# A change to a kernel

A Trainium2 kernel in raw Bass. Each change is traced through the code before it is run; then its result is given, and at the end why.

## The inputs

From the reference program:

~~~python
D_MODEL = 1024
BATCH = 1
SEQ = 256
DEPTH = 2
CHUNK = 64
N_A_LAYERS = DEPTH // 2
N_B_LAYERS = DEPTH - N_A_LAYERS
MIX_WIDTH = D_MODEL
MEM_TOKENS = 256
MEM_HEADS = 4
MEM_WIDTH = D_MODEL // 4
MEM_HEAD_DIM = MEM_WIDTH // MEM_HEADS
A_WIDTH = MIX_WIDTH - MEM_WIDTH
A_HEADS = 4
A_HEAD_DIM = A_WIDTH // A_HEADS
A_CONV = 4
B_HEAD_DIM = 64
B_HEADS = A_WIDTH // B_HEAD_DIM
B_WIDTH = B_HEADS * B_HEAD_DIM
BAND_CHUNKS = 9
BAND = BAND_CHUNKS * CHUNK
KV_PAD = BAND - CHUNK
MAX_REL = 128
REL_SIZE = MAX_REL + CHUNK
D_FF = ((8 * D_MODEL // 3 + 127) // 128) * 128
FFN_CONV = 3
A_IN = 4 * A_WIDTH + 2 * A_HEADS + MEM_WIDTH
B_IN = B_WIDTH + MEM_WIDTH
EPS = 1e-6
GRID_W = 64
CTX_LEN = 256
NA_HEADS = 8
NA_HEAD_DIM = 64
NA_WIDTH = NA_HEADS * NA_HEAD_DIM
NA_KH = 8
NA_KW = 16
HG_HEADS = 4
HG_KEY_DIM = 128
HG_VAL_DIM = 128
HG_KEY = HG_HEADS * HG_KEY_DIM
HG_VAL = HG_HEADS * HG_VAL_DIM
HG_CHUNK = 32
D_FF_2 = 2816
CONV_W = 3
N_EVEN = (DEPTH + 1) // 2
N_ODD = DEPTH // 2
def setup_inputs(seed=0):
    out = dict(first_inputs(seed))
    for name, value in second_inputs(seed + 1).items():
        if name != "x":
            out[name + "_2"] = value
    return out
def setup_inputs(seed=0):
    import zlib
    import numpy as np
    out = dict(_drawn_inputs(seed))
    spreads = {}
    factors = {'a_conv_b': 6.293,
     'ffn_conv_b': 3.687,
     'norm_mix_w_2': 4.556,
     'norm_ffn_w_2': 5.873,
     'na_rpb_2': 8.0,
     'hg_lb_logits_2': 8.0,
     'hg_norm_w_2': 8.0,
     'od_conv_b_2': 64.0,
     'ffn_conv_b_2': 8.0,
     'final_norm_w_2': 8.228}
    for name, (base, spread) in spreads.items():
        noise = np.random.default_rng([zlib.crc32(name.encode()), seed]).standard_normal(out[name].shape)
        drawn = base * np.exp(spread * noise) if base else spread * noise
        out[name] = __import__('jax').numpy.asarray(drawn.astype(out[name].dtype))
    for name, factor in factors.items():
        out[name] = (out[name] * factor).astype(out[name].dtype)
    return out
~~~

## The kernel

This version passes the check below. Parts that the changes do not touch are left out, as marked.

~~~python
import concourse.bass as bass
from concourse import mybir
from contextlib import ExitStack
FP = mybir.dt.float32
FR = mybir.dt.float32r
U32 = mybir.dt.uint32
ACT = mybir.ActivationFunctionType
ALU = mybir.AluOpType
AXX = mybir.AxisListType.X
P = 128
D = 1024
KB = D // P
T = 256
# ... lines 14 to 63 left out
    jobs, unit, number, banked, last, ada, seen, split = {}, 0, 0, 0, [], {}, 0, [0]
# ... lines 65 to 77 left out
        jobs[name] = out
# ... lines 79 to 83 left out
B_BEGUN = {n: (6, 7, 0, 1, 2, 3, 4) for n in range(2)}
# ... lines 85 to 125 left out
def build(nc, io, out):
    JN = JOBS
    with ExitStack() as ctx:
# ... lines 129 to 146 left out
        ones = sb("ones", [P, P])
# ... lines 148 to 150 left out
        var = sb("var", [P, T])
# ... lines 152 to 180 left out
        sq = area(arena_floats - KB * T, KB, T)
# ... lines 182 to 213 left out
        rs2 = area(12544, T)
# ... lines 215 to 237 left out
        def vc(name, c=0, n=1):
            at = VECS[name][0] + c
            return vec[:, at:at + n]
# ... lines 241 to 248 left out
        Dn = [psum(f"D{i}") for i in range(4)]
        M0 = psum("M0")
        N0 = psum("N0")
# ... lines 252 to 280 left out
        FB = {0: [L[0], L[1], Dn[2], Dn[3]], 1: [N0, Dn[1], L[0], L[1]], 2: [L[0], L[1], N0, L[0]]}
        def ffn_bank(i, r):
            return FB[i if isinstance(i, int) and i < 2 else 2][r]
        NARROW = ([Dn[0], Dn[1]], [Dn[2][:, 0:T], Dn[2][:, T:512]], [N0[:, 0:T], Dn[3][:, 0:T]])
        WIDE = ([Dn[0], Dn[1], L[0], L[1]], [Dn[2][:], Dn[3][:]], [N0[:, 0:T], m_rows])
        ld = {n: sem(f"ld_{n}") for n in ("x", "vec", "con", "gate", "ctx", "band", "nbias", "hcons")}
        raw_full = [sem(f"raw_full{i}") for i in range(RING)]
        ld_mem = [sem(f"ld_mem{i}") for i in range(4)]
        ld_first = [sem(f"ld_first{i}") for i in range(3)]
        raw_used = [sem(f"raw_used{i}") for i in range(RING)]
        unit_hi = sem("unit_hi")
        job_done, job_evac = sem("job_done"), sem("job_evac")
# ... lines 293 to 299 stand in the diff
            "ml_post", "ml_rv", "ml_rs", "ml_h", "mix_hi_done", "mix_lo_done", "ffn_half", "ffn_low", "ffn_free", "ffn_y", "ffn_h", "ffn_act", "hdh_done", "hdl_done", "down_done",
            "at_sc", "at_max", "at_exp", "at_nrm", "at_tp", "at_pt", "at_o", "hgf_sig", "hgq_silu",
            "lb_in", "lb_exp", "hg_fg", "hg_g", "hg_b", "hg_bd", "hg_e", "hg_kd", "hg_vb", "hg_att", "hg_kdt",
            "hg_am", "hg_u", "hg_st", "hg_o", "hg_sq", "hg_ss", "hg_rv", "hg_rs", "hg_h", "od_h")}
        MIX = {"memA": 2, "ml": 4, "memB": 6, "B": 12, "hg": 16, "na": 20, "od": 24}
# ... lines 305 to 319 left out
        def _(sp):
# ... lines 321 to 327 left out
            sp.dma_start(gw[:], io["gate"]).then_inc(ld["gate"], 16)
# ... lines 329 to 338 left out
            for k in range(KB):
                sp.wait_ge(R["t_done"], KB * N_FINAL + k + 1)
# ... lines 341 to 343 left out
        def _(gp):
            nc.gpsimd.memset(ones[:], 1.0).then_inc(R["ones_set"], 1)
            nc.gpsimd.memset(sc[:], 0.0).then_inc(R["sc_clear"], 1)
# ... lines 347 to 354 left out
            gp.wait_ge(R["rs_done"], 4)
# ... lines 356 to 360 left out
            gp.wait_ge(R["mix_lo_done"], MIX["hg"])
            gp.dma_start(nbias, io["nax"]).then_inc(ld["nbias"], 16)
        @block.scalar
        def _(act):
            A = nc.scalar
            made, stats, applied, copied = [0], [0], [0], [0]
# ... lines 367 to 371 left out
            def rows_out():
                name, j = MODS[copied[0]]
                if copied[0] % 4 == 3:
                    act.wait_ge(*used(j.unit))
                    if copied[0] > 3:
                        act.wait_ge(R["ada_turned"], copied[0] // 4)
                    A.activation(ada_row[:], m_rows, ACT.Copy).then_inc(R["ada_out"], 1)
# ... lines 379 to 384 left out
            def jobs(name, after=None):
                for n, j in enumerate(JOBS[name]):
                    upto(ahead(j.unit))
                    if after:
                        if LAST[j.unit] == j.number + 1:
                            upto(ahead(j.unit) + 1)
                        act.wait_ge(job_evac, j.banked + 1)
                        after(n, j)
            def square(src, i):
                A.activation(sq[:, 2 * i:2 * i + 2, :], src[:, 2 * i:2 * i + 2, :], ACT.Square) \
                    .then_inc(R["sq_done"], 1)
            def root(dst=rs[:]):
                stats[0] += 1
                act.wait_ge(R["rv_done"], stats[0])
                A.activation(dst, var[:], ACT.Sqrt).then_inc(R["rs_done"], 1)
            def stat(src, ready):
                for i in range(4):
                    act.wait_ge(*ready(i))
                    square(src, i)
                root()
            def apply(shift=None, col=0, before=None):
# ... lines 406 to 409 left out
                for k in range(KB):
                    act.wait_ge(R["t_done"], base + k + 1)
# ... lines 412 to 479 left out
            def ffn(name, f, func):
# ... lines 481 to 495 left out
                def gate(i):
# ... lines 497 to 545 left out
            for i in range(4):
                b2, c = slice(2 * i, 2 * i + 2), slice(512 * i, 512 * i + 512)
                act.wait_ge(ld_mem[i], 16)
                A.activation(h_hi[:, b2, T:512], t[:, b2, :], ACT.Copy).then_inc(R["ctx_hi"], 1)
# ... lines 550 to 553 left out
                A.activation(whi[0][:, c], raw[0][:, c], ACT.Copy).then_inc(R["piece_hi"] if i < 3 else unit_hi, 1)
# ... lines 555 to 569 left out
            def first_silu():
                act.wait_ge(ld["vec"], 16)
                act.wait_ge(R["sc_clear"], 1)
                A.activation(sc[:, :, 6:8], vc("cc", 0, 16).rearrange("p (k n) -> p k n", n=2), ACT.Silu) \
                    .then_inc(R["cc_ready"], 1)
# ... lines 575 to 623 left out
                A.activation(mix_hi[:, 3 * i:3 * i + 3, :], m_hm[:, 3 * i:3 * i + 3, :], ACT.Copy) \
                    .then_inc(R["mix_hi_done"], 1)
            upto(JOBS["a_out"][0].unit)
            act.wait_ge(ld["ctx"], 16)
            for i in range(4):
                square(t, i)
            jobs("mv1")
            root(rs2)
            def a_rows(n, j):
                square(x, n)
                rows_hi(lambda k: vc("ffn_g", k), n)
            jobs("a_out", a_rows)
            upto(JOBS["ffn0"][2].unit)
            root()
            ffn("ffn0", 0, ACT.Silu)
            for i in range(4):
                act.wait_ge(R["x_ready"], i + 1)
                square(x, i)
                rows_hi(lambda k: vc("kv_g", k), i)
            for i in range(4):
                rows_hi(lambda k: vc("mix_g", KB + k), i, T)
            upto(JOBS["kv_v0"][0].unit)
            root()
            jobs("kv_k0")
# ... lines 648 to 650 left out
            def ctx_hi(k):
# ... lines 652 to 655 left out
            attention(T_B, len(T_A), 2, NARROW, BESIDE_B, extra={23 + k: (lambda k=k: ctx_hi(k)) for k in range(KB)})
            upto(JOBS["b_out"][2].unit)
            def b_rows(n, j):
                square(x, n)
                rows_hi(lambda k: vc("ffn_g", KB + k), n)
                upto(JOBS["b_out"][3].unit)
            jobs("b_out", b_rows)
            upto(JOBS["ffn1"][2].unit)
            root()
            ffn("ffn1", 1, ACT.Silu)
            for i in range(4):
                act.wait_ge(R["x_ready"], 4 + i + 1)
                square(x, i)
                for c in (2 * i, 2 * i + 1):
                    A.activation(sg[:, c, :], x[:, c, :], ACT.Square, scale=vc("fin_g", c)).then_inc(R["sg_done"], 1)
            root()
# ... lines 672 to 676 left out
            A.activation(rs2, v1, ACT.Sqrt, scale=EPS).then_inc(R["rs1_done"], 1)
# ... lines 678 to 686 left out
            for e in range(2 * HGH + 2):
# ... lines 688 to 730 left out
                if e >= 2 and e % 2 == 0:
                    h = e // 2 - 1
                    act.wait_ge(R["hg_o"], e)
                    A.activation(hf[1][:, h, 0:T], N0[:, 0:T], ACT.Copy).then_inc(R["hg_sq"], 1)
                    A.activation(hf[0][:, h, 0:T], N0[:, 0:T], ACT.Square).then_inc(R["hg_sq"], 1)
                if 1 < e <= 2 * HGH:
                    rows_out()
                if e >= 3 and e % 2 == 1:
                    h = (e - 3) // 2
                    act.wait_ge(R["hg_rv"], h + 1)
                    A.activation(rs[:], var[:], ACT.Sqrt).then_inc(R["hg_rs"], 1)
# ... lines 742 to 749 left out
            root()
            act.wait_ge(R["mod_ready"], 2)
            apply(lambda k: mod[:, 0, 24 + k, 0:1])
            ffn("ffn2", 2, ACT.Gelu)
# ... lines 754 to 758 left out
            root()
# ... lines 760 to 774 left out
            root()
            apply(lambda k: mod[:, 1, 24 + k, 0:1])
            ffn("ffn3", 3, ACT.Gelu)
            stat(x, ffn_parts(3))
# ... lines 779 to 785 stand in the diff
            def sync():
                dve.wait_ge(dve_step, steps[0])
            def lo(v):
                dve.wait_ge(unit_hi, SPLIT[v] + 1)
# ... lines 790 to 792 left out
            def upto(v):
                while made[0] <= min(v, NU - 1):
                    if made[0] not in ADA_UNITS:
                        lo(made[0])
                    made[0] += 1
            def bank(j):
                return L[j.banked % 2]
            def jobs(name, evac, after={}):
                for n, j in enumerate(JOBS[name]):
                    upto(ahead(j.unit))
                    dve.wait_ge(job_done, j.number + 1)
                    evac(n, j, bank(j)).then_inc(job_evac, 1)
                    if n in after:
# ... lines 806 to 811 stand in the diff
                step(V.tensor_scalar(var[:], N0[:, 0:T], 1.0 / dim, EPS, ALU.mult, ALU.add))
                sync()
                V.reciprocal(var[:], var[:]).then_inc(R["rv_done"], 1)
            def apply(g, src=None, dst=None, shift=None, col=0, before=None, to_h=True):
                src = x if src is None else src
                dst = t if dst is None else dst
                dve.wait_ge(R["rs_done"], stats[0])
                if before:
                    dve.wait_ge(job_done, before)
                for k in range(KB + 1):
                    if k < KB:
                        V.scalar_tensor_tensor(dst[:, k, :], src[:, k, :], g(k), rs[:], ALU.mult, ALU.mult) \
                            .then_inc(R["t_done"], 1)
                    if to_h and k:
                        q = k - 1
                        dve.wait_ge(R["h_hi_done"], rounded[0] + q + 1)
                        a, b = h_lo[:, q, col // T, :], h_hi[:, q, col:col + T].bitcast(FP)
                        if shift is None:
# ... lines 830 to 833 left out
                applied[0] += 1
                if to_h:
                    rounded[0] += KB
            def rows_lo(g, i, col=0):
                for c in (2 * i, 2 * i + 1):
                    dve.wait_ge(R["h_hi_done"], rounded[0] + c + 1)
                    V.scalar_tensor_tensor(h_lo[:, c, col // T, :], x[:, c, :], g(c), h_hi[:, c, col:col + T].bitcast(FP),
                                           ALU.mult, ALU.subtract).then_inc(R["h_lo_done"], 1)
                if i == 3:
                    rounded[0] += KB
# ... lines 844 to 858 left out
            def attention(tl, t0, g0, mixbase, banks, beside={}, evac=None, after={}):
# ... lines 860 to 862 left out
                for s in range(pairs + 2):
                    fillers = [(i, *beside.get(i, (None, None))) for i in (2 * s, 2 * s + 1)]
                    if s < pairs:
                        for i in (2 * s, 2 * s + 1):
# ... lines 867 to 869 left out
                            if a["bias"] is None:
# ... lines 871 to 897 left out
                    for i, kind, j in fillers:
                        if kind == 1:
                            dve.wait_ge(job_done, j.number + 1)
                            evac[j](bank(j)).then_inc(job_evac, 1)
                        if i in after:
                            after[i]()
                    if 0 <= s - 2 < pairs and s % 2:
                        gg = (s - 2) // 2
                        m = tl[4 * gg]["mix"]
# ... lines 907 to 913 stand in the diff
                    rows_lo(g, n)
                def evac(n, j, b):
                    if gate is None:
                        dst = x[:, 2 * n:2 * n + 2, :]
                        return V.tensor_tensor(dst, dst, pair(b[:]), ALU.add)
# ... lines 919 to 925 stand in the diff
                u0 = JOBS[name][-1].unit - 3 * NI + 1
                d0 = SPLIT[JOBS[name][0].unit]
                at = VECS["ffn_conv"][0] + 8 * NI * f
# ... lines 929 to 968 left out
                    V.tensor_tensor(f_h, f_h, f_s, ALU.mult).then_inc(R["ffn_h"], 1)
                def hidden(i, h_=hd_hi[:], l_=hd_lo[:]):
                    dve.wait_ge(R["hdh_done"], i + (f * NI + 1))
# ... lines 972 to 978 stand in the diff
                multiply(0)
                hidden(0)
                upto(u0 + 4)
# ... lines 982 to 986 left out
                n0 = steps[0]
                per = 5 if scaled else 7
                with dve.Fori(2, NI - 1) as i:
                    steps[0] = (i - 2) * per + n0
# ... lines 991 to 996 left out
                steps[0] = n0 + per * (NI - 3)
                made[0] = u0 + 3 * (NI - 1) + 1
# ... lines 999 to 1007 left out
                for n in range(4):
# ... lines 1009 to 1012 left out
                    if gate is None:
# ... lines 1014 to 1018 left out
                        if g is not None and n:
                            dve.wait_ge(R["x_ready"], 4 * f + n)
                            rows_lo(g, n - 1)
                    else:
                        for c in range(2):
                            dst = x[:, 2 * n + c, :]
                            ins = V.scalar_tensor_tensor(dst, Dn[n][:, c * T:c * T + T], gate(2 * n + c), dst,
# ... lines 1026 to 1031 left out
                if g is not None:
# ... lines 1033 to 1035 left out
            for i in range(4):
                b2, c = slice(2 * i, 2 * i + 2), slice(512 * i, 512 * i + 512)
                dve.wait_ge(R["ctx_hi"], i + 1)
                V.tensor_tensor(h_lo[:, b2, 1, :], t[:, b2, :], h_hi[:, b2, T:512].bitcast(FP), ALU.subtract) \
                    .then_inc(R["ctx_lo"], 1)
                if i < 3:
                    dve.wait_ge(R["piece_hi"], i + 1)
                else:
                    dve.wait_ge(unit_hi, 1)
                V.tensor_tensor(wlo[0][:, c], raw[0][:, c], whi[0][:, c].bitcast(FP), ALU.subtract) \
                    .then_inc(R["piece_lo"] if i < 3 else raw_used[0], 1)
            made[0] = 1
            V.memset(m_rows, 0.0).then_inc(R["rows_clear"], 1)
# ... lines 1049 to 1055 stand in the diff
            jobs("mv0", to_mkv(0, 1))
            def qk_conv(n, j, b):
                if n >= 2:
                    dve.wait_ge(R["q_silu"], n - 1)
# ... lines 1060 to 1069 left out
            def gate_rows():
                dve.wait_ge(R["gate_T"], 1)
                bias = vc("gate_b", 0, 2)[0:4].unsqueeze(2).to_broadcast([4, 2, T])
# ... lines 1073 to 1076 left out
            def gate_scans():
# ... lines 1078 to 1081 left out
                step(V.tensor_tensor_scan(g4[3], ones[0:4, 0:1].to_broadcast([4, T]), g4[1], 0.0, ALU.mult, ALU.add))
# ... lines 1083 to 1090 left out
            def gate_columns():
# ... lines 1092 to 1096 left out
                V.memset(m_rows, 0.0).then_inc(R["rows_clear"], 1)
# ... lines 1098 to 1120 left out
            def numerator(h):
# ... lines 1122 to 1132 left out
                step(V.scalar_tensor_tensor(ao[:, full, :], Dn[2][:, 0:T], vc("a_head", full), ao[:, full, :],
                                            ALU.mult, ALU.mult))
                step(V.scalar_tensor_tensor(ao[hp, half, :], Dn[2][hp, T:512], vc("a_head", half)[hp],
                                            ao[hp, half, :], ALU.mult, ALU.mult))
            def variance(h):
                dve.wait_ge(R["ml_ss"], h + 1)
                sync()
                V.scalar_tensor_tensor(m_v[:, h, :], N0[:, 0:T], 1.0 / MD, m_d2, ALU.mult, ALU.add) \
# ... lines 1141 to 1166 left out
            for i in range(2):
                b3 = slice(3 * i, 3 * i + 3)
                dve.wait_ge(R["ml_h"], 4 * i + 4)
                dve.wait_ge(R["mix_hi_done"], MIX["memA"] + i + 1)
                V.tensor_tensor(mix_lo[:, b3, :], m_hm[:, b3, :], mix_hi[:, b3, :].bitcast(FP), ALU.subtract) \
                    .then_inc(R["mix_lo_done"], 1)
            def modulation(layer, c0, c1, ready, gains, fin=None):
                dve.wait_ge(R["ada_turned"], 6 * layer + c1 // 8)
                bias = vc("ada_b", 48 * layer + c0, c1 - c0).unsqueeze(2).to_broadcast([P, c1 - c0, 2])
                step(V.tensor_tensor(mod[:, layer, c0:c1, :], m_cols[:, 48 * layer + c0:48 * layer + c1, :], bias, ALU.add))
                sync()
                for slot, blk, c, name, at in gains:
                    step(V.scalar_tensor_tensor(gain[:, slot, :], mod[:, layer, blk:blk + KB, c], 1.0,
                                                vc(name, at, KB), ALU.add, ALU.mult))
                sync()
                if fin is not None:
                    step(V.tensor_tensor(gain[:, fin, :], gain[:, fin, :], vc("fin_g", 0, KB), ALU.mult))
                    sync()
                V.tensor_copy(mod_mark[:], ones[:, 0:1]).then_inc(R["mod_ready"], 1)
# ... lines 1186 to 1199 stand in the diff
            def store_v(n):
                def run(b):
                    step(V.tensor_scalar(bv[:, 0, 256 * n:256 * n + 256], b[:, 0:T], rs_col[:, 0:1], None, ALU.mult))
# ... lines 1203 to 1207 left out
            jobs("kv_k0", lambda n, j, b: store_k(0)(b))
# ... lines 1209 to 1218 left out
            lg = vc("hg_lb", 0, 16).rearrange("p (l d h) -> p l d h", l=2, d=2)
# ... lines 1220 to 1223 left out
            def ctx_rows(k):
                if k >= 2:
                    c = k - 2
                    dve.wait_ge(R["h_hi_done"], rounded[0] + c + 1)
                    V.scalar_tensor_tensor(h_lo[:, c, 1, :], ctx_t[c % 2], mod[:, 0, c, 1:2],
                                           h_hi[:, c, T:512].bitcast(FP), ALU.add, ALU.subtract).then_inc(R["h_lo_done"], 1)
                    dve.wait_ge(R["h_lo_done"], rounded[0] + c + 1)
                if k < KB:
                    dve.wait_ge(ld["ctx"], 32)
                    dve.wait_ge(R["rs_done"], 2)
                    V.scalar_tensor_tensor(ctx_t[k % 2], ctxx[:, k, :], gain[:, 0, k:k + 1], rs2, ALU.mult, ALU.mult) \
                        .then_inc(R["ctx_t"], 1)
                if k == KB + 1:
                    rounded[0] += KB
            between = {22 + k: (lambda k=k: ctx_rows(k)) for k in range(KB + 2)}
            between[5] = lambda: dve.wait_ge(ld["band"], 16)
            attention(T_B, len(T_A), 2, MIX["ml"], NARROW, BESIDE_B, stores, between)
            upto(JOBS["b_out"][2].unit)
            residual("b_out", g=lambda k: vc("ffn_g", KB + k))
            ffn("ffn1", 1, CAUSAL3, scaled=False)
# ... lines 1244 to 1251 left out
            dve.wait_ge(R["ss_done"], stats[0] + 1)
            stats[0] += 1
# ... lines 1254 to 1257 left out
            V.reciprocal(var[:], var[:]).then_inc(R["rv_done"], 1)
# ... lines 1259 to 1298 left out
            def decays(e):
                d = e % 2
                dve.wait_ge(R["hg_g"], e + 1)
                order = (lambda ap: ap[:, ::-1]) if d else (lambda ap: ap)
# ... lines 1303 to 1358 left out
            for i in range(1, passes + 3):
# ... lines 1360 to 1381 left out
                if i >= 4 and i % 2 == 0:
                    dve.wait_ge(R["mix_hi_done"], MIX["B"] + h + 1)
                    V.tensor_tensor(mix_lo[:, 4 + h, :], hf[0][:, h, T:512], mix_hi[:, 4 + h, :].bitcast(FP),
                                    ALU.subtract).then_inc(R["mix_lo_done"], 1)
                if i >= 3 and i % 2:
# ... lines 1387 to 1390 left out
                    V.reciprocal(var[:], var[:]).then_inc(R["hg_rv"], 1)
# ... lines 1392 to 1404 left out
            def noise_columns():
                dve.wait_ge(R["ada_turned"], 10)
# ... lines 1407 to 1414 left out
            attention(T_N, len(T_A) + len(T_B), 10, MIX["hg"], WIDE, BESIDE_N,
                      {JOBS["e_nv1"][0]: lambda b: store_nv(3, None, b)})
            residual("e_out", lambda k: mod[:, 0, 16 + k, 0:1])
            stat()
            apply(lambda k: gain[:, 2, k:k + 1], shift=lambda k: mod[:, 0, 24 + k, 0:1])
            ffn("ffn2", 2, CENTRED3, lambda k: mod[:, 0, 40 + k, 0:1])
            stat()
# ... lines 1422 to 1428 left out
            def short_conv(n):
                dve.wait_ge(job_evac, JOBS["o_cu"][2 * n + 1].banked + 1)
                at = VECS["od_conv"][0] + 8 * n
                if n:
                    dve.wait_ge(R["mix_lo_done"], MIX["na"] + n)
# ... lines 1434 to 1437 left out
            def short_lo(n):
                dve.wait_ge(R["mix_hi_done"], MIX["na"] + n + 1)
# ... lines 1440 to 1451 left out
            residual("o_out", lambda k: mod[:, 1, 16 + k, 0:1])
            stat()
            apply(lambda k: gain[:, 4, k:k + 1], shift=lambda k: mod[:, 1, 24 + k, 0:1])
            modulation(1, 40, 48, 5, [])
            ffn("ffn3", 3, CENTRED3, lambda k: mod[:, 1, 40 + k, 0:1])
            stat()
            apply(lambda k: vc("fin_w2", k), to_h=False)
# ... lines 1459 to 1465 stand in the diff
                return ins
            def row_cols(src, k, c, n):
                if src == "mix":
                    return [q[:, k, c:c + n] for q in (mix_hi, mix_lo)]
                return [h_hi[:, k, c:c + n], h_lo[:, k, :, :] if n > T else h_lo[:, k, c // T, c % T:c % T + n]]
            def job(j, first=False, h_base=None, mixed=None, parts=(0, 1), order=range(KB), mid=None, begin=True, end=True,
# ... lines 1472 to 1475 left out
                if 0 in parts and begin:
                    if ready is None:
# ... lines 1478 to 1481 left out
                halves = (0,) if j.kind == "fm2" else parts
                def product(part, k, start, stop):
                    if j.kind in ("fm", "ffn"):
# ... lines 1485 to 1497 left out
                if first:
                    for n, k in enumerate(order):
                        if h_base is not None:
                            pe.wait_ge(R["h_lo_done"], h_base + k + 1)
                        if mixed is not None:
                            pe.wait_ge(R["mix_lo_done"], mixed(k))
                        if ready is not None:
                            ready(k)
                        for part in halves:
                            ins = product(part, k, begin and n == 0 and part == 0, end and n == len(order) - 1)
                        if mid and n == 5:
                            mid()
# ... lines 1510 to 1513 left out
                if 1 in parts and end:
                    ins.then_inc(job_done, 1)
            def jobs(name, fresh=False, after={}, mixed=None, order=range(KB), mid=None, begun={}):
                for n, j in enumerate(JOBS[name]):
                    rest = [k for k in order if k not in begun.get(n, ())]
                    job(j, n in begun or n == 0 and (fresh or mixed is not None), h_in[0] if fresh else None, mixed,
                        order=rest, mid=mid, begin=n not in begun)
                    if n == 0 and fresh:
                        h_in[0] += KB
                    if n in after:
                        after[n]()
            def turn(n):
                pe.wait_ge(R["ada_out"], n + 1)
                for c in range(2):
                    ins = mm(m_cols[:, 8 * n + c:8 * n + 8:2, :], ada_row[:, c * P:c * P + P], cn("fold"), start=True, stop=True)
                ins.then_inc(R["ada_turned"], 1)
            def modulate(n, first=False):
                v, u = MODS[n][1].unit, n % 4
                if u == 0 and not first:
                    turn(n // 4 - 1)
                pe.wait_ge(raw_full[v % RING], 16 * (v // RING + 1))
                for i in range(2):
                    for g in range(4):
                        k = 2 * g + i
                        ins = mm(m_rows[32 * g:32 * g + 8, :], sc[:, k, 6 - 2 * u:14 - 2 * u],
                                 raw[v % RING][:, k * 256:k * 256 + 256], start=i == 0 and u == 0, stop=i == 1 and u == 3)
                ins.then_inc(raw_used[v % RING], 1)
            def sums(i):
                pe.wait_ge(R["sq_done"], 4 * stats[0] + i + 1)
                for k in (2 * i, 2 * i + 1):
                    ins = mm(N0[:, 0:T], ones[:, 0:P], sq[:, k, :], start=k == 0, stop=k == KB - 1)
# ... lines 1545 to 1563 stand in the diff
                if lead:
                    job(beside[0][1], parts=(0,))
                for s in range(pairs + 2):
                    if s < pairs:
                        for i in (2 * s, 2 * s + 1):
# ... lines 1569 to 1573 left out
                            mm(SB_[g % len(SB_)][:, 0:a["w"]], a["q"], a["k"], start=True, stop=True) \
                                .then_inc(R["at_sc"], 1)
                    for i in (2 * s, 2 * s + 1)[lead and s == 0:]:
# ... lines 1577 to 1579 left out
                        elif kind == "part":
                            job(j[0], True, None, mixed, order=j[1], begin=j[2], end=False)
                        elif kind is not None:
                            job(j, parts=(kind,))
                        if i in after:
                            after[i]()
                    if 0 <= s - 2 < pairs:
# ... lines 1587 to 1592 left out
                        for kb in range(last + 1):
                            for c, a in enumerate(two):
                                q0 = a["qb"] * P
                                ins = mm(OB[(g0 + gg) % 2][a["pr"]:a["pr"] + 64, q0:q0 + P], a["v"][kb],
# ... lines 1597 to 1609 left out
            def boundary_sums(i):
                pe.wait_ge(R["sq_done"], 4 * stats[0] + i + 1)
                for k in (2 * i, 2 * i + 1):
                    mm(N0[:, 0:T], ones[:, 0:P], sq[:, k, :], start=k == 0, stop=k == KB - 1, skip_group_check=True)
                pe.wait_ge(R["sg_done"], 2 * i + 2)
                for k in (2 * i, 2 * i + 1):
                    ins = mm(N0[:, T:512], ones[:, 0:P], sg[:, k, :], start=False, stop=k == KB - 1, skip_group_check=True)
                if i == 3:
                    ins.then_inc(R["ss_done"], 1)
                    stats[0] += 1
            def ffn(name, f, mid=None, behind=sums):
# ... lines 1621 to 1623 left out
                def wide(w, bank, part, k):
                    mm(bank[:], w[0][:, k, part * P:part * P + P], h_all[:, k, 0:512],
                       start=k == 0, stop=False, skip_group_check=True)
                def rest(w, bank, part):
                    for k in range(KB):
                        ins = mm(bank[:, T:512], w[1][:, k, part * P:part * P + P], h_hi[:, k, 0:T],
# ... lines 1630 to 1633 left out
                def first_chunk():
# ... lines 1635 to 1637 left out
                    for k in range(KB):
                        pe.wait_ge(R["h_lo_done"], h_in[0] + k + 1)
                        for part in range(2):
                            wide(w, ffn_bank(0, part), part, k)
                        if mid and k == 5:
# ... lines 1643 to 1648 stand in the diff
                    w = weights(slot)
                    for part in range(2):
                        r = 2 * which + part
                        if isinstance(i, int) and i == 1 and part == 0 and which == 0:
                            pe.wait_ge(R["rv_done"], stats[0])
# ... lines 1654 to 1663 left out
                def down(r, i, first=False):
# ... lines 1665 to 1667 left out
                    w = [q[(w0 + r) % RING][:].rearrange("p (k n) -> p k n", n=D) for q in (whi, wlo)]
                    for kt in range(2):
                        for c in range(KB):
                            ins = mm3(Dn[c // 2][:, (c % 2) * T:(c % 2) * T + T],
                                      [q[:, kt, c * P:c * P + P] for q in w],
                                      [q[:, kt, :] for q in (hd_hi, hd_lo)],
                                      first and kt == 0 and c % 2 == 0, False)
                    ins.then_inc(job_done, 1)
                def last_down():
# ... lines 1677 to 1680 left out
                    w = [q[(w0 + r) % RING][:].rearrange("p (k n) -> p k n", n=D) for q in (whi, wlo)]
                    for c in range(KB):
# ... lines 1683 to 1688 left out
                        if c == 5 and behind:
                            behind(0)
# ... lines 1691 to 1696 left out
                down(1, 1, first=True)
# ... lines 1698 to 1706 left out
                if behind:
                    for n in (1, 2, 3):
                        behind(n)
            def first_ready(k):
                pe.wait_ge(R["ctx_lo"], k // 2 + 1)
                if k < 6:
                    pe.wait_ge(R["piece_lo"], k // 2 + 1)
                else:
# ... lines 1715 to 1721 stand in the diff
                pe.wait_ge(R["rows_clear"], 1)
                for i in range(2):
                    for g in range(4):
                        ins = mm(m_rows[32 * g:32 * g + 8, :], gw[:, 2 * g + i, :], t[:, 2 * g + i, :],
                                 start=i == 0, stop=i == 1)
                ins.then_inc(R["gate_parts"], 1)
            def gate_fold():
                pe.wait_ge(R["gate_copy"], 1)
                for which in range(2):
                    ins = mm(M0[0:4, which * T:which * T + T], cn("fold")[:, 4 * which:4 * which + 4], ada_row[:],
                             start=True, stop=True)
                ins.then_inc(R["gate_T"], 1)
            jobs("a_qm", fresh=True, after={0: gate_products})
# ... lines 1735 to 1743 left out
            def scores(h):
# ... lines 1745 to 1747 left out
                mm(Dn[1][:, 0:T], sel, g_row[0:4, 4, :], start=True, stop=True)
                mm(Dn[1][:, T:512], sel, g_row[0:4, 5, :], start=True, stop=True)
                for sb_, (c, w) in enumerate(((0, T), (T, P))):
                    q0 = T - w
                    mm(Dn[0][:, c:c + w], ak[:, full, sb_ * P:sb_ * P + P], aq[:, full, q0:T],
                       start=True, stop=False)
                    ins = mm(Dn[0][:, c:c + w], ak[hp, half, sb_ * P:sb_ * P + P], aq[hp, half, q0:T],
                             start=False, stop=True)
                ins.then_inc(R["ml_s"], 1)
            def weighted(dst, lhs):
                mm(dst, lhs(0), m_p[:, 0:T], start=True, stop=False)
                return mm(dst[:, P:T], lhs(1), m_p[:, T:T + P], start=False, stop=True)
            pe.wait_ge(R["em_ready"], 1)
            pe.wait_ge(R["q_silu"], 6)
            pe.wait_ge(R["cc_ready"], 1)
            pe.wait_ge(R["rows_clear"], 2)
            pe.wait_ge(R["mix_lo_done"], MIX["memA"])
            scores(0)
            job(JOBS["a_o"][1])
            for h in range(MH):
# ... lines 1768 to 1776 left out
                weighted(Dn[3][:, 0:T], lambda s: ones[:, 0:P]).then_inc(R["ml_num"], 1)
                if h < 2:
                    job(JOBS["a_o"][2], parts=(h,))
                pe.wait_ge(R["ml_sq"], 2 * h + 2)
                mm(N0[:, 0:T], ones[:, 0:P], m_sq[:, 0, :], start=True, stop=False)
                mm(N0[:, 0:T], ones[hp, 0:P], m_sq[hp, 1, :], start=False, stop=True).then_inc(R["ml_ss"], 1)
                modulate(2 * h, h == 0)
                modulate(2 * h + 1)
            jobs("mk1")
# ... lines 1786 to 1795 stand in the diff
                ins = mm(Dn[2][:, tb:tb + 1], rs[0:1, tb * P:tb * P + P], ones[0:1, 0:1], start=True, stop=True)
            ins.then_inc(R["rs_turn"], 1)
            def b_mixed(k):
                return MIX["memB"] + k + 1 if k < 6 else MIX["ml"] + k - 5
# ... lines 1800 to 1807 stand in the diff
                ba, bb = L[ja.banked % 2], L[jb.banked % 2]
                def still(half, k):
                    return [q[:, k, half * P:half * P + P] for q in w]
# ... lines 1811 to 1814 left out
                pe.wait_ge(R["h_lo_done"], h_in[0])
# ... lines 1816 to 1819 left out
                for k in range(KB):
                    pe.wait_ge(R["h_lo_done"], h_in[0] + k + 1)
# ... lines 1822 to 1826 left out
                h_in[0] += KB
# ... lines 1828 to 1832 left out
            def head_sums(h):
                pe.wait_ge(R["hg_sq"], 2 * h + 2)
                mm(N0[:, T:512], ones[:, 0:P], hf[0][:, h, 0:T], start=True, stop=True).then_inc(R["hg_ss"], 1)
            for e in range(2 * HGH):
                h, d = e // 2, e % 2
                pe.wait_ge(R["hg_kd"], e + 1)
                for tb in range(2):
                    mm(Dn[0][:, tb * P:tb * P + P], s_k[d][:, tb * P:tb * P + P], s_q[d][:, tb * P:tb * P + P],
# ... lines 1841 to 1855 left out
                for tb in range(2):
                    mm(Dn[1][:, 0:P], s_kt[:, 2 + tb, :], hv[:, 2 + tb, h * P:h * P + P], start=tb == 0,
                       stop=tb == 1)
                for tb in range(2):
                    ins = mm(Dn[2 + tb][:], s_kt[:, tb, :], s_vb[:, tb, :], start=True, stop=True)
# ... lines 1861 to 1881 left out
            pe.wait_ge(R["mix_lo_done"], MIX["hg"])
# ... lines 1883 to 1898 left out
def kernel(**inputs):
# ... lines 1900 to 1903 left out
    def rows(m):
        return np.ascontiguousarray(m.T.reshape(KB, P, -1).transpose(1, 0, 2))
# ... lines 1906 to 1925 left out
    late = np.concatenate([ada[0][8:], ada[1]])
# ... lines 1927 to 1953 left out
    parts = {
# ... lines 1955 to 1989 left out
    late = (np.arange(384) // 64 == 1) | (np.arange(384) // 64 == 5)
# ... lines 1991 to 2010 left out
~~~

## The check

Each version is built for the chip and then run in the instruction-level simulator with its race detector on. The run must end, and the outputs must be finite and agree with the reference within bounds. A version can fail by a data race, a semaphore race, a deadlock, NaN or inf, wrong values, a read of memory that it has not written, or a refusal by the build. The simulator fills memory that was never written with NaN and refuses most reads of bytes that still belong to an earlier tile.

## Change 1, to the kernel above

~~~diff
--- before.py
+++ after.py
@@ -293,7 +293,7 @@
         out_done = sem("out_done")
         dve_step, act_step = sem("dve_step"), sem("act_step")
         R = {n: sem(n) for n in (
-            "ones_set", "sc_clear", "cc_ready", "rows_clear", "ada_out", "ada_turned", "ctx_hi", "ctx_lo", "piece_hi", "piece_lo", "sq_done", "ss_done", "rv_done", "rs_done", "t_done",
+            "ones_set", "sc_clear", "cc_ready", "rows_clear", "ada_out", "ada_turned", "ctx_hi", "ctx_lo", "piece_hi", "piece_lo", "sq_done", "ss_part", "ss_copy", "ss_done", "rv_done", "rs_done", "t_done",
             "h_hi_done", "h_lo_done", "rs_turn", "ctx_t", "sg_done", "v1_done", "rs1_done", "x_ready", "mod_ready", "q_silu", "o_sig",
             "gate_parts", "gate_copy", "gate_T", "gate_in", "gate_e", "gate_l", "row_ready", "em_exp", "em_ready",
             "acol_T", "acol_ready", "ml_s", "ml_arg", "ml_e", "ml_mask", "ml_p", "ml_num", "ml_sq", "ml_ss",
@@ -779,7 +779,7 @@
         @block.vector
         def _(dve):
             V = nc.vector
-            steps, made, stats, applied, rounded = [0], [0], [0], [0], [0]
+            steps, made, stats, applied, rounded, gathered = [0], [0], [0], [0], [0], [0]
             def step(ins):
                 ins.then_inc(dve_step, 1)
                 steps[0] = steps[0] + 1
@@ -806,6 +806,10 @@
                         after[n]()
             def pair(ap):
                 return ap.rearrange("p (a b) -> p a b", b=T)
+            def gather():
+                gathered[0] += 1
+                dve.wait_ge(R["ss_part"], gathered[0])
+                V.tensor_copy(var[:], N0[:, 0:T]).then_inc(R["ss_copy"], 1)
             def stat(dim=D):
                 dve.wait_ge(R["ss_done"], stats[0] + 1)
                 stats[0] += 1
@@ -907,7 +911,7 @@
                         dve.wait_ge(R["mix_hi_done"], mixbase + gg + 1)
                         V.tensor_tensor(mix_lo[:, m, :], OB[(g0 + gg) % 2], mix_hi[:, m, :].bitcast(FP),
                                         ALU.subtract).then_inc(R["mix_lo_done"], 1)
-            def residual(name, gate=None, g=None):
+            def residual(name, gate=None, g=None, behind_first=None):
                 def rows(n):
                     upto(JOBS[name][-1].unit)
                     dve.wait_ge(job_evac, JOBS[name][n].banked + 1)
@@ -919,7 +923,10 @@
                     d = [x[:, 2 * n + c, :] for c in range(2)]
                     step(V.scalar_tensor_tensor(d[0], b[:, 0:T], gate(2 * n), d[0], ALU.mult, ALU.add))
                     return V.scalar_tensor_tensor(d[1], b[:, T:512], gate(2 * n + 1), d[1], ALU.mult, ALU.add)
-                jobs(name, evac, {} if g is None else {n: (lambda n=n: rows(n - 1)) for n in range(1, 4)})
+                hooks = {} if g is None else {n: (lambda n=n: rows(n - 1)) for n in range(1, 4)}
+                if behind_first:
+                    hooks[0] = behind_first
+                jobs(name, evac, hooks)
                 if g is not None:
                     rows(3)
             def ffn(name, f, offsets, gate=None, scaled=True, g=None):
@@ -972,7 +979,8 @@
                     V.tensor_tensor(l_, f_h, h_.bitcast(FP), ALU.subtract).then_inc(R["hdl_done"], 1)
                 upto(u0 + 2)
                 if not scaled:
-                    stat()
+                    gather()
+                    stat(32 * D)
                     dve.wait_ge(R["rs_done"], stats[0])
                 convolve(0)
                 upto(u0 + 3)
@@ -1049,7 +1057,8 @@
             upto(1)
             def to_mkv(layer, which):
                 return lambda n, j, b: V.tensor_copy(mkv[:, layer, which, :], b[:])
-            stat()
+            gather()
+            stat(32 * D)
             jobs("mk0", to_mkv(0, 0))
             dve.wait_ge(ld["vec"], 16)
             apply(lambda k: vc("mix_g", k))
@@ -1186,14 +1195,15 @@
                 dve.wait_ge(R["mod_ready"], ready)
             jobs("mk1", to_mkv(1, 0))
             jobs("mv1", to_mkv(1, 1))
-            stat()
+            gather()
             modulation(0, 0, 16, 1, [(0, 8, 1, "mix_w2", 0), (1, 8, 0, "mix_w2", 0)], fin=1)
-            residual("a_out", g=lambda k: vc("ffn_g", k))
+            residual("a_out", g=lambda k: vc("ffn_g", k), behind_first=lambda: stat(32 * D))
             ffn("ffn0", 0, CAUSAL3, scaled=False, g=lambda k: vc("kv_g", k))
             for i in range(4):
                 rows_lo(lambda k: vc("mix_g", KB + k), i, T)
             upto(JOBS["kv_v0"][0].unit)
-            stat()
+            gather()
+            stat(32 * D)
             dve.wait_ge(R["rs_done"], stats[0])
             def store_k(n):
                 return lambda b: V.tensor_tensor(bk[:, 2 * n:2 * n + 2, :], pair(b[:]), over_rows(rs[:]), ALU.mult)
@@ -1459,7 +1469,7 @@
         @block.tensor
         def _(pe):
             mm = nc.tensor.matmul
-            stats, h_in = [0], [0]
+            stats, parts, h_in = [0], [0], [0]
             def mm3(dst, w, h, start, stop):
                 for n, (a, b) in enumerate(((0, 0), (0, 1), (1, 0))):
                     ins = mm(dst, w[a], h[b], start=start and n == 0, stop=stop and n == 2, skip_group_check=True)
@@ -1545,19 +1555,28 @@
                 if i == 3:
                     ins.then_inc(R["ss_done"], 1)
                     stats[0] += 1
-            def stat():
-                for i in range(4):
-                    sums(i)
-            def last_sums():
-                sums(2)
-                sums(3)
-            def residual(name, mixed, order=range(KB), late=False, begun={}):
+            def partial_sums():
+                for i in range(2):
+                    for g in range(4):
+                        if i == 0:
+                            pe.wait_ge(R["sq_done"], 4 * stats[0] + g + 1)
+                        ins = mm(N0[32 * g:32 * g + 32, 0:T], ones[:, 0:32], sq[:, 2 * g + i, :],
+                                 start=i == 0, stop=i == 1)
+                ins.then_inc(R["ss_part"], 1)
+                parts[0] += 1
+            def fold_sums():
+                pe.wait_ge(R["ss_copy"], parts[0])
+                mm(N0[:, 0:T], ones[:, 0:P], var[:], start=True, stop=True).then_inc(R["ss_done"], 1)
+                stats[0] += 1
+            def residual(name, mixed, order=range(KB), begun={}, after=None):
                 if name == "e_out":
                     pe.wait_ge(R["mix_lo_done"], MIX["na"])
-                first = 2 if begun else 1
-                jobs(name, after={first: lambda: sums(0), first + 1: lambda: sums(1)}, mixed=mixed, order=order, begun=begun)
-                if not late:
-                    last_sums()
+                if after is None:
+                    after = {1: lambda: sums(0), 2: lambda: sums(1)}
+                jobs(name, after=after, mixed=mixed, order=order, begun=begun)
+                if after and 1 in after:
+                    sums(2)
+                    sums(3)
             def attention(tl, t0, g0, mixbase, banks, beside={}, after={}, mixed=None, lead=False):
                 pairs = len(tl) // 2
                 SB_, PT_, OB = banks
@@ -1643,6 +1662,8 @@
                             mid()
                     for part in range(2):
                         rest(w, ffn_bank(0, part), part)
+                    if mid:
+                        fold_sums()
                     h_in[0] += KB
                 def chunk(unit_used, slot, i, which):
                     pe.wait_ge(*unit_used)
@@ -1715,7 +1736,8 @@
                     pe.wait_ge(*used(0))
             job(JOBS["mk0"][0], True, ready=first_ready)
             pe.wait_ge(R["ones_set"], 1)
-            stat()
+            partial_sums()
+            fold_sums()
             jobs("mv0")
             def gate_products():
                 pe.wait_ge(ld["gate"], 16)
@@ -1786,10 +1808,12 @@
             turn(1)
             jobs("mv1")
             pe.wait_ge(R["ml_post"], MH)
-            stat()
-            residual("a_out", lambda k: MIX["memA"] + (k // 3 + 1 if k < 6 else 0), [6, 7, 0, 1, 2, 3, 4, 5], late=True)
-            ffn("ffn0", 0, last_sums, behind=None)
-            jobs("kv_k0", fresh=True, mid=stat)
+            partial_sums()
+            residual("a_out", lambda k: MIX["memA"] + (k // 3 + 1 if k < 6 else 0), [6, 7, 0, 1, 2, 3, 4, 5],
+                     after={0: fold_sums})
+            ffn("ffn0", 0, partial_sums, behind=None)
+            jobs("kv_k0", fresh=True, mid=partial_sums)
+            fold_sums()
             jobs("b_qm", fresh=True)
             pe.wait_ge(R["rs_done"], stats[0])
             for tb in range(2):
@@ -1800,8 +1824,8 @@
             attention(T_B, len(T_A), 2, MIX["ml"], NARROW, BESIDE_B, mixed=b_mixed, lead=True)
             turn(3)
             h_in[0] += KB
-            residual("b_out", b_mixed, [6, 7, 0, 1, 2, 3, 4, 5], late=True, begun=B_BEGUN)
-            ffn("ffn1", 1, last_sums, behind=boundary_sums)
+            residual("b_out", b_mixed, [6, 7, 0, 1, 2, 3, 4, 5], begun=B_BEGUN, after={})
+            ffn("ffn1", 1, partial_sums, behind=boundary_sums)
             def split_entry(ja, jb):
                 s = weight_slot(ja.unit)
                 w = [r[s][:].rearrange("p (k n) -> p k n", n=256) for r in (whi, wlo)]
~~~

### Trace

1. The hunks, in order.
- Two semaphores are added, `ss_part` and `ss_copy`.
- The vector side gains the counter `gathered`.
- A new `gather()` copies `N0[:, 0:T]` to `var`.
- The vector `residual` gains `behind_first`, run as hook 0.
- The vector `ffn` with `scaled=False` does `gather(); stat(32 * D)`.
- The first statistic does the same.
- Before `a_out`, `stat()` becomes `gather()`, and `stat(32 * D)` moves behind job 0 of `a_out`. The statistic before `kv_k0` becomes gather plus stat.
- The tensor side gains the counter `parts`.
- `stat` and `last_sums` give way to `partial_sums` and `fold_sums`. `residual` takes `after`.
- `first_chunk` ends with `fold_sums()` when `mid` is set.
- The call sites at the start, `a_out`, `ffn0`, `kv_k0`, `b_out` and `ffn1` follow. No scalar-engine line changes.

2. Arithmetic. For g = 0, k is 0 and 1; for g = 3, k is 6 and 7. `ones[:, 0:32]` puts the sum of those two blocks into each of 32 rows, at partitions 32g to 32g+31. The fold with `ones[:, 0:P]` adds 128 rows, so each group counts 32 times. `stat(32 * D)` divides by 32·1024, which gives the mean. The scale is right.

3. Accumulation bits. Do the four open groups in bank N0 disturb each other? Each has `start` at i = 0 and `stop` at i = 1, on its own 32-partition quadrant. The Trainium skill's PSUM page states that the clear covers a bank times the quadrants written, so the groups are independent. The fold starts afresh over all four quadrants.

4. Operands. `var` is `sb("var", [P, T])` and `ones` is `sb("ones", [P, P])`, made by the same helper with no dtype given. The copy reads one PSUM input and writes SBUF, which VectorE may do. Output starts 0, 32, 64 and 96 are column-tile positions. All are legal.

5. Counts. `partial_sums` runs at the start, after `ml_post`, in `ffn0`, in `kv_k0` and in `ffn1`: five times. `gather` runs at the start, before `modulation(0, 0, 16, ...)`, in `ffn0`, before `kv_k0` and in `ffn1`: five times. `stats` on the tensor side advances in the fold, which matches the vector `stats`. For `sq_done`, the first call waits for 1 to 4 and the second for 5 to 8, the old numbers. They agree.

6. Reuse of `var` and N0. Can `gather` overwrite `var` while the scalar `Sqrt` reads it? The squares that lead to `ss_part` stand after the previous `root` on the in-order scalar queue. The fold waits `ss_copy` before it rewrites N0, and `stat` waits `ss_done` before it rewrites `var`. Those edges close the reuse.

7. `ffn0` and `ffn1`. `mid` fires at k = 5 and waits for four squares. Those need evacuations and not later tensor work. The fold then waits for the vector engine, which passes `upto(u0 + 2)` first. The scalar engine does `upto(JOBS["ffn0"][2].unit)` before `root()`. For chunk 1, `pe.wait_ge(R["rv_done"], stats[0])` guards N0, with `stats` already advanced. This place closes on the printed lines.

8. `kv_k0`. The fold comes after all jobs of that name. Could the bank alternation of L hold a third job while the vector engine waits in `stat`? The evacuation is `store_k(0)(b)` for every n, which indicates a single job. The vector engine also does `upto(JOBS["kv_v0"][0].unit)` before its statistic, and the scalar engine does the same before `root()`. Balanced.

9. `residual`. For `b_out`, `after={}` issues no sums and `ffn1` does them all. For `a_out`, only key 0 is present, so the closing sums are skipped. With `None`, sums 0 and 1 follow jobs 1 and 2, and sums 2 and 3 follow at the end, as before.

10. `a_out`, where the statistic moved. Vector order is now `gather()`, `modulation`, then `jobs("a_out")` with n = 0: `upto(ahead(j.unit))`, the `job_done` wait, the evacuation, and only then `stat(32 * D)`, which raises `rv_done` to 2. Modulation needs `ada_turned` ≥ 2, and `turn(1)` is issued before `mv1`; that part passes.

11. The scalar side there is `upto(JOBS["a_out"][0].unit)`, four squares, `jobs("mv1")`, `root(rs2)`, then `jobs("a_out", a_rows)`. `root` waits `rv_done` ≥ 2. Which high halves exist by then? They reach the larger of a0 = the unit of `a_out[0]` and `ahead(mv1)`.

12. The vector engine, before evacuating job 0, needs `lo(v)` for every weight unit up to `ahead(a0)`, and `lo` waits `unit_hi` ≥ `SPLIT[v] + 1`. The definition of `ahead` is left out. Its use `if LAST[j.unit] == j.number + 1: upto(ahead(j.unit) + 1)` fits a distance of RING − 1: one unit further becomes possible only when this job frees its slot. `upto(JOBS["b_out"][2].unit)` ahead of `b_out` fits a distance of 2.

13. With mv1 at unit u and a0 = u + 1 (the tensor order is `mv1`, then `a_out`, with no `modulate` printed between), a distance of 2 gives these numbers. The scalar engine has made up to u + 2 when it enters `root(rs2)`. The vector engine wants u + 3. Unit u + 3 is converted only in the scalar `jobs("a_out", ...)`, behind the root. The root waits for `rv_done`, which waits for the vector `stat`, which stands behind `upto(u + 3)`. The ring is closed for any distance of 1 or more. Only a distance of 0, or an ADA unit at exactly that place, would open it.

14. Before the change, `stat()` preceded `jobs("a_out")`, so `rv_done` came first and the scalar engine could go on. No scalar line moved with the new position. The fold itself is reachable: job 0 has its weights and `ss_copy` precedes. The missing link is the vector engine's prefetch of low halves.

15. Weighing. The sums, counts, banks and reuse hold. The one serious finding is the cycle at `a_out`: vector `upto(ahead(a0))`, scalar `root(rs2)`, vector `stat`. It holds on every schedule if `ahead` looks at least one weight unit forward, which its name and uses support but no printed line proves. The forecast is a hang there.

Verdict before the run: it deadlocks (chance of passing: 30 in 100).

### Result

The version deadlocked.

~~~text
DeadlockException: Deadlock detected!
simulate(): machine quiescent with 12 timeline(s) still parked — deadlock:
  Core 0: DVE waits for ACT, ACT waits for DVE.
  The program has branches, so an instruction said to be still to come may never run.
  Core 0: DVE is stuck at I-2099 (TensorTensor, kernel.py:791): unit_hi (Sem121) is 19 and must be >= 20. ACT I-346 (Activation, kernel.py:371) would add 1, but comes 2 instructions after I-343, where ACT is stuck; 99 more instructions would add to it.
  Core 0: ACT is stuck at I-343 (Activation, kernel.py:399): rv_done (Sem141) is 1 and must be >= 2. DVE I-2105 (Reciprocal, kernel.py:818) would add 1, but comes 3 instructions after I-2099, where DVE is stuck; 8 more instructions would add to it.
  Core 0: PL is stuck at I-134 (DMACopy, kernel.py:356): rs_done (Sem142) is 1 and must be >= 4. ACT I-343 (Activation,
~~~

## Trying a fix

Steps 10 to 13 found this ring. DVE at line 791 needs `unit_hi` 20 and sees 19; ACT's `root(rs2)` needs `rv_done` 2 and sees 1. The repair moves that root behind the evacuation of `a_out` job 0, matching the vector order whatever distance `ahead` returns.

~~~diff
--- before.py
+++ after.py
@@ -629,6 +629,7 @@
                 square(t, i)
             jobs("mv1")
-            root(rs2)
             def a_rows(n, j):
+                if n == 0:
+                    root(rs2)
                 square(x, n)
                 rows_hi(lambda k: vc("ffn_g", k), n)
~~~

ACT now converts every unit that DVE wants for job 0 and waits for its evacuation before `rv_done`. DVE raises `job_evac` before `stat`, so both proceed. The root still precedes the first square of `x`, so `sq`, `var` and N0 keep their reuse edges, and `rs_done` keeps its count. The risk is a hidden fault in the later folds of `ffn0`, `kv_k0` or `ffn1`, which the hang never reached; their printed orders look closed. Chance of passing: 83 in 100.

The patched version passed the check.

The run confirms that moving `root(rs2)` clears the ring and that the later folds in `ffn0`, `kv_k0` and `ffn1` complete; the patched version was not run on a chip. The patch cures the fault and keeps the whole change, but the `Sqrt` into `rs2` now waits for job 0's evacuation. Both versions of `jobs` call `ahead(j.unit)`, but `ahead` and the scalar `upto` are left out, so "whatever distance `ahead` returns" rests in part on lines that are not printed. Calling the scalar `upto(ahead(JOBS["a_out"][0].unit))` before `root(rs2)` is another likely repair, untested.

## Why change 1 failed

The deciding rule comes from the code: two in-order engines stop when each waits for an increment that stands behind the other's wait. Before the change, the vector `stat()` stood ahead of `residual("a_out", ...)`, so it answered the scalar root before it asked for the next high half. The Trainium skill's hang page names unsatisfiable semaphore waits as a cause of hangs, so a chip would hang too (not run).

The trace in hindsight. The forecast was right, and steps 11 to 14 decided it. Steps 12 and 13 rested on the left-out `ahead`: "fits a distance of 2" and "mv1 at unit u and a0 = u + 1" were guesses. The result settles that the vector engine wanted a high half that the scalar engine had not yet made. It does not confirm the value 2. Step 8 inferred a single `kv_k0` job from `store_k(0)(b)`, which no message confirms. The patched version passes with the sums and counts of steps 2 to 9 untouched.

To carry over. When the work that raises a semaphore is moved behind a job on one engine, list the waits that the job makes first, its prefetch included. Then check whether an engine that must answer them is held, directly or through other engines, by a wait for that semaphore.
